# A change to a kernel

A Trainium2 kernel in raw Bass. Each change is traced through the code before it is run; then its result is given, and at the end why.

## The inputs

From the reference program:

~~~python
D_MODEL = 2048
BATCH = 1
SEQ = 512
DEPTH = 1
MEM_LEN = 256
MIX_W = D_MODEL
LRU_W = MIX_W // 4
LRU_BLOCKS = 4
LRU_CONV = 4
LRU_C = 8.0
ML_W = 3 * MIX_W // 8
ML_HEADS = 4
ML_DH = ML_W // ML_HEADS
ML_QKV_BLOCK = 4
ML_CONV = 4
ML_CHUNK = 128
MO_W = MIX_W - LRU_W - ML_W
MO_HEADS = 6
MO_DH = MO_W // MO_HEADS
MOBA_BLOCK = 256
MOBA_TOPK = 3
MOBA_Q_CHUNK = 16
XA_HEADS = 4
XA_DH = 128
XA_W = XA_HEADS * XA_DH
RMS_EPS = 1e-6
LN_EPS = 1e-5
NEG_INF = -1e30
SPLIT_SIZES = (LRU_W, LRU_W, ML_W, ML_W, ML_W, ML_HEADS, ML_HEADS, MO_W, MO_W, MO_W, MO_W)
IN_COLS = sum(SPLIT_SIZES)
SPLIT_POINTS = tuple(int(v) for v in np.cumsum(SPLIT_SIZES)[:-1])
N_MEM = 256
EPS = 1e-6
NEG = -1e30
POOL_WINDOWS = (2, 4, 8, 16)
POOL_GROUPS = 4
POOL_GW = D_MODEL // 8
POOL_W = POOL_GROUPS * POOL_GW
SWA_CONFIGS = ((128, 1), (512, 4), (2048, 16))
SWA_GROUPS = 3
SWA_HPG = 4
SWA_HEADS = SWA_GROUPS * SWA_HPG
HEAD_DIM = 128
SWA_QKV = SWA_HEADS * HEAD_DIM
BLK = 128
GLA_HEADS = 4
def setup_inputs(seed=0):
    out = dict(first_inputs(seed))
    for name, value in second_inputs(seed + 1).items():
        if name != "x":
            out[name + "_2"] = value
    return out
def setup_inputs(seed=0):
    import zlib
    import numpy as np
    out = dict(_drawn_inputs(seed))
    spreads = {}
    factors = {'lru_ba': 8.0,
     'lru_bx': 8.0,
     'ml_conv_b': 3.846,
     'ml_bi': 8.0,
     'ml_norm_g': 5.972,
     'xa_norm_g': 8.0,
     'mem_norm_g': 8.0,
     'g_mem_2': 8.0,
     'pool_scale_2': 21.849,
     'w_alpha_2': 4.757,
     'b_alpha_2': 8.0,
     'g_gla_2': 8.0,
     'w_br_swa_2': 3.183}
    for name, (base, spread) in spreads.items():
        noise = np.random.default_rng([zlib.crc32(name.encode()), seed]).standard_normal(out[name].shape)
        drawn = base * np.exp(spread * noise) if base else spread * noise
        out[name] = jnp.asarray(drawn.astype(out[name].dtype))
    for name, factor in factors.items():
        out[name] = (out[name] * factor).astype(out[name].dtype)
    return out
~~~

## The kernel

This version passes the check below. Parts that the changes do not touch are left out, as marked.

~~~python
from contextlib import ExitStack
import concourse.bass as bass
from concourse import mybir
ALU = mybir.AluOpType
ACT = mybir.ActivationFunctionType
AX = mybir.AxisListType.X
F32 = mybir.dt.float32
F32R = mybir.dt.float32r
U32 = mybir.dt.uint32
P = 128
T = 512
NT = T // P
D = 2048
KT = D // P
M = 256
# ... lines 16 to 29 left out
GLA_HEADS, GLA_DK, GLA_DV, GLA_CHUNK = 4, 128, 256, 64
# ... lines 31 to 37 left out
PHASES = [("kv", 32, 2), ("lru", 16, 8), ("ml", 36, 18), ("moba", 48, 24), ("wout", 32, 16),
# ... lines 39 to 72 left out
        self.sem, self.names = sem, names.split()
# ... lines 74 to 76 left out
class Chain:
    def __init__(self, eng, sem):
        self.eng, self.sem, self.base, self.n = eng, sem, 0, 0
# ... lines 80 to 83 left out
    def inc(self, ins):
        ins.then_inc(self.sem, 1)
        self.n += 1
    def enter(self, i, per):
        self.before = self.base + self.n
        self.per, self.base, self.n = per, self.before + i * per, 0
# ... lines 90 to 92 left out
def build(nc, a, out, stop=None):
    with ExitStack() as ctx:
        base = (nc.sbuf_base + 63) // 64 * 64
        place = [base]
        def take(size):
            at = place[0]
            place[0] += (size + 63) // 64 * 64
            return at
        def at(name, shape, offset, dt=F32):
            return nc.alloc_sbuf_tensor_at(name, shape, dt, offset=offset)
        def keep(name, shape, dt=F32):
# ... lines 104 to 106 left out
            return at(name, shape, take(n), dt)
        class Region:
            def __init__(self, *stretches):
                self.stretches = [list(s) for s in stretches]
            def __call__(self, name, shape, dt=F32):
# ... lines 112 to 115 left out
                for s in self.stretches:
                    if s[0] + n <= s[1]:
                        s[0] += n
                        return at(name, shape, s[0] - n, dt)
# ... lines 120 to 123 left out
        ht_hi = at("ht_hi", [P, KT, T], ht_hi_at, F32R)
        ht_lo = at("ht_lo", [P, KT, T], ht_lo_at, F32R)
# ... lines 126 to 128 left out
        xy_at = take(KT * T * 4)
        xy = at("xy", [P, KT, T], xy_at)
        kv1_at = take(8192)
        k1, v1 = at("k1", [P, 4, M], kv1_at), at("v1", [P, 4, 2, P], kv1_at + 4096)
        kv2_at = take(8192)
        k2, v2 = at("k2", [P, 4, M], kv2_at), at("v2", [P, 4, 2, P], kv2_at + 4096)
        dist = keep("dist", [P, T])
        ident = keep("ident", [P, P])
# ... lines 137 to 150 left out
        S = [psum(f"s{i}") for i in range(4)]
        TB = [psum("t0"), psum("t1")]
        def sem(name):
            return ctx.enter_context(nc.semaphore(name))
# ... lines 155 to 171 left out
        def wait(eng, ev, name, task=0):
            eng.wait_ge(ev.sem, ev.value(name, task))
        pro = Region((m_at, m_end))
        mem_tok = pro("mem_tok", [P, 4, D])
        x_t = at("x_t", [P, KT, T], m_at)
        stack = [pro(f"stack{i}", [P, P]) for i in range(3)]
        lru_wa, lru_wx = pro("lru_wa", [P, 4, P]), pro("lru_wx", [P, 4, P])
        x_tok = at("x_tok", [P, NT, D], xy_at)
# ... lines 180 to 182 left out
        unread = at("unread", [P, D], kv1_at)
        r_diag = at("r_diag", [P, 8, P], kv2_at)
        x_n = [at(f"x_n{i}", [P, T], kv2_at + 4096 + 2048 * i) for i in range(2)]
# ... lines 186 to 190 left out
        ml = Region((m_at, m_at + 27648), (m_at + 32768, m_end))
        mb = Region((m_at + 27648, m_at + 32768))
        m_up, m_uc = ml("m_up", [P, 3 + T]), ml("m_uc", [P, T])
        m_q, m_k = ml("m_q", [P, 4, T]), ml("m_k", [P, 3, T])
# ... lines 195 to 208 stand in the diff
        a_st = mo("a_st", [P, 12])
        a_strip = mo("a_strip", [P, T])
        nrm = Region((m_at, m_end))
# ... lines 212 to 215 left out
        b_l = [nrm("b_l0", [P, 1024]), at("b_l1", [P, 1024], m_at + 8192)]
# ... lines 217 to 221 left out
        gf_row = at("gf_row", [P, D], m_at)
        lr_at = m_at + 7 * 2048
        lr_raw, lr_w = at("lr_raw", [P, KT, 16], lr_at), at("lr_w", [P, KT * 32 + 96], lr_at + 1024, F32R)
        x3u = at("x3u", [P, NT, T], lr_at + 4096 + 64)
        n_diag = at("n_diag", [P, NT, P], o_at)
        g_vt = at("g_vt", [P, NT, GLA_HEADS * GLA_DV], xy_at)
# ... lines 228 to 239 stand in the diff
        e_th, e_tmp = [mg("e_th0", [P, T]), mg("e_th1", [P, T])], mg("e_tmp", [P, T])
        yh = at("yh", [P, 8, T], m_at, F32R)
        yl = at("yl", [P, 8, T], m_at + 16384, F32R)
        y_f = at("y_f", [P, 8, T], m_at + 16384)
# ... lines 244 to 255 left out
        p_w = at("p_w", [P, 4, 2, 2, P], kv1_at)
# ... lines 257 to 265 left out
        c_l = at("c_l", [P, 1024], kv1_at)
        c_pt = at("c_pt", [P, 2, T], kv1_at + 4096)
        x3t = at("x3t", [P, NT, D], m_at)
        g_row = at("g_row", [P, D], m_at + 32768)
        y_tok = at("y_tok", [P, NT, D], xy_at)
# ... lines 271 to 282 left out
        def need(eng, s, n):
            if ready(n):
                eng.wait_ge(s, n)
# ... lines 286 to 295 left out
        in_ss, in_root, in_rec, in_diag, r_rows, r_mem_kept = [sem(f"in_{n}") for n in "ss root rec diag rows mem_kept".split()]
# ... lines 297 to 301 left out
        mlg_pe, mlg_act, mlg_dve = events("mlg_pe", "gates g"), events("mlg_act", "ln rows gc"), \
            events("mlg_dve", "rows")
        ml_pe = events("ml_pe", "qk0 v0 qk1 v1 qk2 la0 lb0 v2 o0 la1 o1 sa0 sb0 sc0 lb1 num0 o2 sa1 sb1 sc1 num1 "
                       "y0 y1 y2")
        ml_act = events("ml_act", "th0 q0 th1 vt0 q1 th2 vt1 q2 o0 f0 d0 vt2 o1 f1 d1 o2 z0 z1 root z2")
# ... lines 307 to 312 stand in the diff
        gla_yd = events("gla_yd", "y0 y1")
        lr_in, lr_hi, lr_ready, glr_done, glr_kept = [sem(n) for n in "lr_in lr_hi lr_ready glr_done glr_kept".split()]
        gv_done, gv_act, gv_dve = sem("gv_done"), sem("gv_act"), sem("gv_dve")
# ... lines 316 to 326 left out
        ml_gate, ml_conv, ml_var = events("ml_gate", "rows"), sem("ml_conv"), sem("ml_var")
# ... lines 328 to 333 left out
        def m_ew(hh, kt, t, n=1):
# ... lines 335 to 345 left out
        BANKS = [S, [proj[0], proj[1], TB[0], TB[1]]]
        VB = [[TB[0], TB[1], proj[0], proj[1]], S]
        MEM_V, MEM_K, X_BANK = [proj, S[0:2]], [TB, S[2:4]], [proj[0], proj[1], TB[0], TB[1]]
# ... lines 349 to 351 left out
        def gla_kv(c):
            bank = (S[1], S[2], S[3], TB[1])[2 * (c % 2) + c // 4]
# ... lines 354 to 364 left out
        def stack_rows(eng, s, part=slice(None)):
            rows, r = [], 0
            for name, n in STACKS[s]:
                rows.append((name, r, n))
                r += n
            for name, r, n in rows[part]:
# ... lines 371 to 374 left out
        def _(sp):
            def half(b, j, src, n=P, ks=8, off=0, s=None):
                slot = j % RING
                if s is None:
                    need(sp, lo_done, th(b, j) - RING)
# ... lines 380 to 393 left out
            def kv_rows(j):
                need(sp, lo_done, j + 1 - RING)
# ... lines 396 to 429 left out
            for pair in range(ML_PAIRS):
                for u in range(9):
                    c = (C_ML_U, C_ML_O, C_ML_Z)[u // 3] + 384 * pair + P * (u % 3)
                    unit(H4["ml"], 18 * pair + 2 * u, w1, c)
# ... lines 434 to 465 left out
            def merge_loads(name, w_branch, branch):
# ... lines 467 to 469 left out
                def body(b, i, last=False):
                    for t in range(4):
                        if t < 3 or not last:
                            gate(b, 2 + 3 * t, i * 4 + (t + 1))
                        half(b, 4 + 3 * t if t < 3 or not last else 11, w_branch[:, bass.ds((i * 4 + t + 1) * P - P, P)])
# ... lines 475 to 542 left out
        def _(pe):
            def bank_wait(b, q):
                need(pe, bank_free[q % 2], b + q // 2)
            def accumulate(b, j, dst, kts, kk, hi, lo, cols, first, last, fresh=None, done=True, step=1, part=False):
                slot = j % RING
                pe.wait_ge(lo_done, th(b, j))
                for n, kt in enumerate(kts):
# ... lines 550 to 554 left out
                    for m, (w, x) in enumerate(((wh, hi), (wh, lo), (wl, hi))):
                        ins = pe.matmul(dst, w, x[:, kt, c0:c1], start=first and n == 0 and m == 0,
                                        stop=last and n == len(kts) - 1 and m == 2)
# ... lines 558 to 572 left out
            def transposes(dst, srcs):
                for n, src in enumerate(srcs):
                    k, m = src.shape
                    ins = pe.transpose(dst[0:m, n * P:n * P + k], src, ident[0:k, 0:k])
# ... lines 577 to 580 left out
            def params(dst, stacks):
                at_col = 0
                for s in stacks:
                    n = sum(x[1] for x in STACKS[s])
                    ins = pe.transpose(dst[:, at_col:at_col + n], stack[s][0:n, :], ident[0:n, 0:n])
# ... lines 586 to 629 left out
            for n in range(WARM):
                pe.transpose(S[3][:, n % NT * P:n % NT * P + P], ident[:], ident[:])
# ... lines 632 to 681 left out
            qb = Q2["ml"]
            for pr in range(ML_PAIRS):
                def signal(ins, name):
                    assert ml_pe.names.index(name) == order[0], name
                    order[0] += 1
                    ins.then_inc(ml_pe.sem, 1)
                order = [0]
                h0, q0 = 18 * pr, 9 * pr
                def ml_unit(u, behind={}):
                    unit(H4["ml"], h0 + 2 * u, qb, q0 + u, behind=behind)
                def ml_qkv(x):
# ... lines 693 to 701 left out
                    for m, src in enumerate((m_uc[:], m_uc[:], m_up[:, 3:3 + T])):
                        ins = pe.matmul(S[m][:], m_bd[:, m, x, :], src, start=True, stop=True)
                    signal(ins, f"qk{x}")
                def ml_v(x):
# ... lines 706 to 708 left out
                    signal(transposes(TB[0], blocks(m_hf[:, x * T:(x + 1) * T])), f"v{x}")
                def ml_o(x):
# ... lines 711 to 717 left out
                    signal(transposes(TB[(1, 0, 0)[x]], blocks((m_uc, m_up, m_uc)[x][:, 3 * (x % 2):3 * (x % 2) + T])), f"o{x}")
                def ml_rows(hh):
                    h = 2 * pr + hh
                    if hh:
                        wait(pe, ml_act, "d0", pr)
# ... lines 723 to 734 stand in the diff
                    wait(pe, ml_dve, "k2", pr)
                    wait(pe, ml_act, "q2", pr)
                    for name, bank, parts in (("a", (S[0], S[2]), ((0, 0),)), ("b", (S[1], S[3]), ((1, 0), (3, 384))),
                                              ("c", (S[2], TB[1]), ((2, 0),))):
# ... lines 739 to 749 left out
                        signal(ins, f"s{name}{hh}")
                def ml_num(hh):
# ... lines 752 to 756 left out
                    signal(ins, f"num{hh}")
                def ml_y():
                    wait(pe, ml_dve, "hn", pr)
                    for x in range(3):
                        signal(transposes(S[x], [m_hr[:, c, x * P:(x + 1) * P] for c in range(NT)]), f"y{x}")
                ml_unit(0, {} if pr else {2: lambda: lru_gates(LRU_BLOCKS - 1)})
                if pr == 0:
                    wait(pe, ml_gate, "rows")
# ... lines 765 to 776 left out
                if pr == 0:
                    wait(pe, mlg_act, "rows")
                    transposes(TB[1], blocks(m_g)).then_inc(mlg_pe.sem, 1)
# ... lines 780 to 803 left out
            def probs_t(n, l, geo, ts):
                offs = [sum(g[1] for g in geo[:t]) * P for t in range(NT)]
                for t in ts:
# ... lines 807 to 809 left out
                    transposes(TB[t % 2], [l[:, offs[t] + x * P:offs[t] + (x + 1) * P] for x in range(geo[t][1])]
# ... lines 811 to 819 left out
            def v_t(y, v):
                pe.wait_ge(*y)
                transposes(TB[0], blocks(v)).then_inc(att_vt, 1)
            def tok(t):
                return lambda b: t[:, b * P:(b + 1) * P]
            def moba_head(b, qb, i, last=False):
# ... lines 826 to 833 left out
                unit(b, 6, qb, 3, behind={1: moba_scores} if last else {
                    1: moba_scores, 11: lambda: moba_probs(i, (0, 1)), 14: lambda: moba_probs(i, (2, 3))})
                if not last:
# ... lines 837 to 884 left out
            def xa_probs(h, ts):
                n = (A_XA + h) * 4
                for t in ts:
# ... lines 888 to 890 left out
                    transposes(TB[t % 2], [b_l[h % 2][:, (2 * t + blk) * P:(2 * t + blk + 1) * P] for blk in range(2)]
# ... lines 892 to 914 left out
            token_sums(Z_X1 + KT, n_acc, TB[1])
# ... lines 916 to 990 left out
            for blk in range(2):
                for t in range(NT):
                    ins = v_rows(blk, t, [KT - 2, KT - 1])
# ... lines 994 to 1001 stand in the diff
                for p2 in range(4):
                    o = (S[0], TB[0])[p2 // 2]
                    c0 = (p2 % 2) * 256
# ... lines 1005 to 1018 left out
            def gla_scores(i):
                wait(pe, gla_dve, "kk", i)
                transposes(TB[0], blocks(g_kk)).then_inc(gla_pe.sem, 1)
# ... lines 1022 to 1033 left out
            def low_rank():
                pe.wait_ge(lr_ready, 1)
                pe.wait_ge(gv_act, 2)
                narrow(TB[1][:], lr_w, 32, HT_H2).then_inc(glr_done, 1)
            for i in range(GLA_HEADS):
                last = i == GLA_HEADS - 1
# ... lines 1040 to 1043 left out
                else:
                    unit(b, 0, qb, 0, fresh=HT_H2, among=low_rank)
                    pe.wait_ge(gv_dve, 2)
                    pe.wait_ge(glr_kept, 1)
# ... lines 1048 to 1051 left out
                unit(b, 4, qb, 2, among=(lambda: gla_scores(i)) if last else None)
                if last:
# ... lines 1054 to 1058 left out
                if last:
# ... lines 1060 to 1062 left out
            def merge(name, yh0, behind=None):
# ... lines 1064 to 1068 left out
                def four(i, begun=True, last=False):
                    b, qb = i * 3 + b0, i * 4 + q0
                    for t in range(4):
                        if t < 3 or not last:
# ... lines 1073 to 1075 left out
                        if t < 3 or not last:
                            branch(b, 4 + 3 * t, qb, 2 * t + 1, proj[1])
                        else:
                            branch(b, 11, qb, 2 * t + 1, TB[0])
# ... lines 1080 to 1114 left out
            def swa_probs(i, x):
# ... lines 1116 to 1119 left out
                transposes(TB[x % 2], [w_l[:, c:c + P] for c in range(c0, c1, P)]).then_inc(swa_pe.sem, 1)
# ... lines 1121 to 1234 left out
        def _(act):
# ... lines 1236 to 1284 left out
            for kt in range(KT):
# ... lines 1286 to 1296 left out
                if 12 <= kt < 14:
                    act.wait_ge(in_rec, 1)
                    for t in range(4 * kt - 48, 4 * kt - 44):
                        act.activation(r_diag[:, t, :], ident[:], ACT.Copy, scale=r_in[:, t:t + 1]).then_inc(in_diag, 1)
# ... lines 1301 to 1374 left out
            for pr in range(ML_PAIRS):
                order = [0]
                def signal(ins, name):
                    assert ml_act.names.index(name) == order[0], name
                    order[0] += 1
                    ins.then_inc(ml_act.sem, 1)
# ... lines 1381 to 1425 left out
                def ml_far(hh):
                    wait(act, mlg_act, "gc")
                    wait(act, ml_pe, f"la{hh}", pr)
# ... lines 1429 to 1460 left out
                if pr == 0:
                    wait(act, mlg_dve, "rows")
# ... lines 1463 to 1465 left out
                if pr == 0:
                    wait(act, mlg_pe, "g")
                    act.activation(m_gc[:], TB[1][:].rearrange("p (c n) -> p c n", n=P), ACT.Copy).then_inc(mlg_act.sem, 1)
# ... lines 1469 to 1504 left out
            def copies(n, pt, geo):
                for t, (b0, nb) in enumerate(geo):
                    act.wait_ge(att_p, n * 4 + t + 1)
                    act.activation(pt[:, b0:b0 + nb, t * P:(t + 1) * P], TB[t % 2][:, 0:nb * P].rearrange("p (b n) -> p b n", n=P),
# ... lines 1509 to 1512 left out
            def moba_head(b, i, begun, last=False):
# ... lines 1514 to 1522 left out
                act.activation(a_vt[:], TB[0][:], ACT.Copy).then_inc(att_vc, 1)
# ... lines 1524 to 1528 left out
                if last:
# ... lines 1530 to 1589 left out
            def xa_copies(h, ts):
                for t in ts:
                    act.wait_ge(att_p, (A_XA + h) * 4 + t + 1)
                    act.activation(b_pt[:, t * M:(t + 1) * M], TB[t % 2][:, 0:M], ACT.Copy).then_inc(att_c, 1)
# ... lines 1594 to 1601 left out
            act.activation(x_r, TB[1][:, 0:16].rearrange("p (t c) -> p t c", c=4)[:, :, 0], ACT.Sqrt, scale=1.0 / D,
                           bias=eps_rms).then_inc(norm_root, 1)
            act.dma_start(gf_row[:], a["final_norm_g"].rearrange("(o d) -> o d", o=1).to_broadcast([P, D])).then_inc(gf_in, 16)
# ... lines 1605 to 1631 left out
            def x2_square(g, t):
                act.wait_ge(x2_t, 4 * g + t + 1)
                need(act, x2_sq, 4 * g + t)
                act.activation(n_t0[:], S[t][:], ACT.Square, accum_out=n_ss[:, 4 * t + g:4 * t + g + 1]).then_inc(x2_sq, 1)
            def x3_square(g, t):
                act.wait_ge(x3_kept, 4 * g + t + 1)
                need(act, x2_sq3, 4 * g + t)
# ... lines 1639 to 1667 left out
            act.wait_ge(x2_ms, 1)
            act.activation(small[:, 40:48], small[:, 40:48], ACT.Sqrt).then_inc(x2_root, 1)
            act.wait_ge(lr_in, 16)
# ... lines 1671 to 1678 stand in the diff
            def v_kept(blk):
                for t in range(2):
                    act.wait_ge(gv_done, 4 * blk + t + 1)
                    act.activation(g_vt[:, t, blk * T:blk * T + T], VB[blk][t][:], ACT.Copy, scale=r_h2[:, t:t + 1]
                                   ).then_inc(gv_act, 1)
            for k in range(KT):
                ahead(H4["gv"], k + 2, 1)
                if k == KT - 2:
# ... lines 1687 to 1692 stand in the diff
                b0, q0 = H4[name], Q2[name]
                def gate(b, j, q, n, t):
                    unit_in(b, j + 1)
                    need(act, bank_free[1], q)
# ... lines 1697 to 1699 left out
                def four(i, last=False):
                    b = i * 3 + b0
                    for t in range(4):
                        if t < 3 or not last:
# ... lines 1704 to 1719 left out
            def gla_root(i):
                wait(act, gla_pe, "o", i)
                for p2 in range(4):
                    o = (S[0], TB[0])[p2 // 2][:, (p2 % 2) * 256:(p2 % 2) * 256 + 256]
# ... lines 1724 to 1729 left out
            def gla_kkt(i):
                wait(act, gla_pe, "kk", i)
                act.activation(g_kkt[:], TB[0][:].rearrange("p (c n) -> p c n", n=P), ACT.Copy).then_inc(gla_kkt_done, 1)
            def gla_logs(i):
                act.wait_ge(gla_zp, i + 1)
# ... lines 1735 to 1740 left out
            def gla_exps(i):
                act.wait_ge(gla_bc, i + 1)
                link.inc(act.activation(g_e[:], g_b[:], ACT.Exp, scale=1.0 / 16))
                link.inc(act.activation(g_y[:], g_b[:], ACT.Exp, scale=-1.0 / 16))
                link.inc(act.activation(g_x[:], g_x[:], ACT.Exp, scale=1.0 / 16))
                act.activation(g_dec[i % 2], g_b[:].rearrange("p (c n) -> p c n", n=64)[:, :, 63], ACT.Exp,
                               scale=1.0 / 16).then_inc(gla_ex, 1)
            for i in range(GLA_HEADS):
                last = i == GLA_HEADS - 1
# ... lines 1750 to 1759 left out
                else:
                    ahead(b, 2)
# ... lines 1762 to 1767 stand in the diff
                else:
                    gla_gate(i, 0)
# ... lines 1770 to 1772 left out
                if not last:
# ... lines 1774 to 1815 left out
            def swa_copy(i, x):
                wait(act, swa_pe, f"p{x}", i)
                c0, c1 = SWA_SETS[x]
                act.activation(w_pt[:, x % 2, 0:c1 - c0], TB[x % 2][:, 0:c1 - c0], ACT.Copy).then_inc(swa_act.sem, 1)
# ... lines 1820 to 1823 left out
            def swa_head(b, i, before):
                for g in range(SWA_GROUPS + 1):
# ... lines 1826 to 1843 left out
                    act.activation(w_vt[:, g, :], TB[0][:], ACT.Copy).then_inc(att_vc, 1)
# ... lines 1845 to 1880 left out
            def merge_sm_gate(b, qb, i, t, x):
                unit_in(b, 5 * t + 1 + 2 * x)
                need(act, bank_free[x], qb + 2 * t)
# ... lines 1884 to 1938 left out
            act.dma_start(g_row[:], a["g_post_2"][0:1, :].to_broadcast([P, D])).then_inc(g_row_in, 16)
            def y2_squares(fb, t):
                need(act, y2_act, 4 * fb + t)
# ... lines 1942 to 1965 left out
            link(act.activation(y_v, eps_rms.to_broadcast([P, 4]), ACT.Sqrt))
# ... lines 1967 to 1970 left out
        def _(dve):
            link = Chain(dve, dve_chain)
            MUL, ADD, SUB, MAX, MIN = ALU.mult, ALU.add, ALU.subtract, ALU.max, ALU.min
# ... lines 1974 to 1990 left out
            def mem_low(k):
                dve.wait_ge(mem_hi, k + 1)
                dve.scalar_tensor_tensor(ht_lo[:, k, 0:M], S[k % 2][:, 0:M], col("mem_norm_g", k),
                                         ht_hi[:, k, 0:M].bitcast(F32), MUL, SUB).then_inc(mem_ready[0], 1)
            def mem_both(k):
# ... lines 1996 to 1998 left out
                dve.scalar_tensor_tensor(ht_lo[:, k, M:T], src, col("g_mem", k), ht_hi[:, k, M:T].bitcast(F32), MUL, SUB
# ... lines 2000 to 2024 left out
            def mem_keys(x):
                for b, bank in enumerate(MEM_K[x]):
                    rows = r_mem[:, M * x:M * x + M].rearrange("p (o n) -> p o n", o=1).to_broadcast([P, 2, M])
                    ins = dve.tensor_tensor((k1, k2)[x][:, 2 * b:2 * b + 2, :], bank[:].rearrange("p (h n) -> p h n", n=M),
                                            rows, MUL)
# ... lines 2030 to 2041 left out
            def low(t, base, ht0, k):
                dve.wait_ge(norm_hi, ht0 + k + 1)
                dve.wait_ge(norm_t, base + k + 1)
                dve.tensor_tensor(ht_lo[:, k, :], t[k % 2][:], ht_hi[:, k, :].bitcast(F32), SUB).then_inc(ht_ready, 1)
# ... lines 2046 to 2065 left out
            link.inc(dve.memset(mlg_w[:, KT * 16:].bitcast(F32), 0.0))
# ... lines 2067 to 2082 left out
            def lru_back(qb, i):
# ... lines 2084 to 2087 left out
                link.inc(dve.tensor_scalar(l_a[:], l_q[:], -1.0, 1.0, MUL, ADD))
                dve.scalar_tensor_tensor(l_s[:], l_q[:], 2.0, l_q[:], SUB, MUL).then_inc(lru_dve.sem, 1)
# ... lines 2090 to 2096 left out
            lru_front(H4["lru"], Q2["lru"], 0)
            dve.wait_ge(mlg_hi, 1)
            hi8 = mlg_w[:, 0:KT * 16].rearrange("p (k n) -> p k n", n=16)
            dve.tensor_tensor(hi8[:, :, 8:16], mlg_raw[:], hi8[:, :, 0:8].bitcast(F32), SUB).then_inc(mlg_ready, 1)
            link.inc(dve.tensor_tensor(gate_sel[0:16, :], ident[0:16, 0:8], ident[0:16, 8:16], ADD))
            link.inc(dve.memset(m_g[:], 0.0))
            link.inc(dve.tensor_scalar(m_neg[:], dist[:, T - P:T], 0.0, -1e30, ALU.is_lt, MUL))
            block_of = dist[:, T - P:T].rearrange("p (b o) -> p b o", o=4)[:, :, 0:1].to_broadcast([P, 32, 4])
            mask4 = m_bdmask[:].rearrange("p (b o) -> p b o", o=4)
            link(dve.tensor_scalar(mask4, block_of, 0.0, None, ALU.is_le))
            link(dve.scalar_tensor_tensor(mask4, block_of, -3.0, mask4, ALU.is_ge, MUL))
            def ml_blocks(pr):
                for m in range(3):
                    for x in range(3):
                        src = m_wd[:, m, 3 * pr + x:3 * pr + x + 1, :].to_broadcast([P, 32, 4])
                        link.inc(dve.tensor_tensor(m_bd[:, m, x, :].rearrange("p (b o) -> p b o", o=4), src, mask4, MUL))
# ... lines 2113 to 2122 left out
            dve.tensor_copy(gate_rows[0:16, :], S[3][0:16, :]).then_inc(ml_gate.sem, 1)
            lru_back(LRU_BLOCKS - 1 + Q2["lru"], LRU_BLOCKS - 1)
            wait(dve, lru_dve, "y", LRU_BLOCKS - 1)
            phase_end()
            link.inc(dve.memset(m_q[64:P, 1, :], 0.0))
# ... lines 2128 to 2133 stand in the diff
                order = [0]
                def signal(ins, name):
                    assert ml_dve.names.index(name) == order[0], name
                    order[0] += 1
                    ins.then_inc(ml_dve.sem, 1)
# ... lines 2139 to 2142 left out
                def ml_conv_silu(x):
# ... lines 2144 to 2148 left out
                    conv(m_uc[:], m_up, lambda j: par[:, PARAM["ml_conv_w"] + 6 * j + k:PARAM["ml_conv_w"] + 6 * j + k + 1],
                         col("ml_conv_b", k)).then_inc(ml_conv, 1)
                    wait(dve, ml_act, f"th{x}", pr)
                    signal(dve.scalar_tensor_tensor(m_uc[:], m_hf[:, x * T:(x + 1) * T], 1.0, m_uc[:], ADD, MUL), f"uc{x}")
                def ml_kv(x):
                    wait(dve, ml_pe, f"qk{x}", pr)
                    signal(dve.tensor_scalar(m_k[:, x, :], S[1][:], 0.5 * ML_DH ** -0.5, None, MUL), f"k{x}")
                    signal(dve.tensor_copy(m_hf[:, x * T:(x + 1) * T], S[2][:]), f"v{x}")
                def ml_ot(x):
                    wait(dve, ml_pe, f"o{x}", pr)
                    t0 = four(TB[(1, 0, 0)[x]][:])
                    if x == 0:
                        ins = dve.tensor_scalar(m_h[:, :, 0, 0:P], t0, 1.0, 0.5, ADD, MUL)
                    elif x == 1:
                        link.inc(dve.tensor_scalar(m_h[:, :, 0, P:ML_DH], t0[:, :, 0:64], 1.0, 0.5, ADD, MUL))
# ... lines 2164 to 2166 left out
                    signal(ins, f"ot{x}")
                def ml_weights(hh):
                    wait(dve, ml_act, f"d{hh}", pr)
                    for name, bank, at0, n in (("a", (S[0], S[2]), 0, T), ("b", (S[1], S[3]), T, T),
                                               ("c", (S[2], TB[1]), 2 * T, T // 2)):
                        wait(dve, ml_pe, f"s{name}{hh}", pr)
                        e = m_e[hh][:, at0:at0 + n]
                        signal(dve.tensor_tensor(e, bank[hh][:, 0:n], e, MUL), f"e{name}{hh}")
                def ml_heads(hh):
# ... lines 2176 to 2180 left out
                    for x in range(2):
                        ins = dve.scalar_tensor_tensor(dd[:, 2 * x:2 * x + 2], dens[x], -1.0, m_gc[:, 2 * x:2 * x + 2, k0],
                                                       MUL, MAX)
                        if x == 0:
                            link.inc(ins)
                    link(ins)
                    for x in range(2):
                        ins = dve.tensor_tensor(dd[:, 2 * x:2 * x + 2], dd[:, 2 * x:2 * x + 2], dens[x], MAX)
                        if x == 0:
                            link.inc(ins)
                    link(ins)
                    link(dve.reciprocal(dd, dd))
                    for t in range(NT):
                        h = m_h[:, t, hh, :]
                        ins = dve.scalar_tensor_tensor(h, m_out(hh, t)[:, 0:ML_DH], dd[:, t:t + 1], h, MUL, MUL)
                        if t < NT - 1:
                            link.inc(ins)
                    signal(ins, f"h{hh}")
                def ml_spread(hh):
                    wait(dve, ml_dve, f"h{hh}", pr)
                    dve.wait_ge(dve_chain, link.base + link.n)
                    for t in range(NT):
                        ins = dve.bn_stats(m_sm[:, 6 * t:6 * t + 6], m_h[:, t, hh, :])
                        if t < NT - 1:
                            link.inc(ins)
                    link(ins)
                    for t in range(NT):
                        ins = dve.bn_aggr(m_mv[:, 2 * t + hh, :], m_sm[:, 6 * t:6 * t + 6])
                        if t < NT - 1:
                            link.inc(ins)
# ... lines 2211 to 2219 left out
                if pr == 0:
                    wait(dve, mlg_act, "ln")
                    link(dve.scalar_tensor_tensor(r_f[0:4, :], r_f[0:4, :], 0.0, r_b[0:4, :], MIN, SUB))
                    for c in range(NT):
                        cc = slice(c * P, (c + 1) * P)
                        link(dve.tensor_tensor_scan(r_b[0:4, cc], ones[0:4, :], r_f[0:4, cc],
                                                    r_b[0:4, c * P - 1:c * P] if c else 0.0, MUL, ADD))
                    link(dve.tensor_tensor(m_g[0:4, :], r_ig[0:4, :], r_b[0:4, :], SUB))
# ... lines 2228 to 2233 stand in the diff
                wait(dve, ml_pe, "v2", pr)
                ml_ot(0)
                ml_ot(1)
# ... lines 2237 to 2250 left out
                for k in range(8):
                    h = m_h[:, k // 2, k % 2, :]
                    ins = dve.tensor_scalar(h, h, m_mv[:, k, 0:1], rs[:, k:k + 1], SUB, MUL)
                    if k < 7:
                        link.inc(ins)
                signal(ins, "hn")
                ml_z(2)
                for x in range(3):
# ... lines 2259 to 2263 left out
                    if x < 2:
                        link.inc(ins)
                signal(ins, "y")
# ... lines 2267 to 2311 left out
            def lows(x, ht0, scale, tiles=range(KT)):
                for k in tiles:
                    dve.wait_ge(norm_hi, ht0 + k + 1)
                    hi = ht_hi[:, k, :].bitcast(F32)
                    if scale is None:
                        ins = dve.tensor_tensor(ht_lo[:, k, :], x[:, k, :], hi, SUB)
                    else:
                        ins = dve.scalar_tensor_tensor(ht_lo[:, k, :], x[:, k, :], scale, hi, MUL, SUB)
# ... lines 2320 to 2337 left out
            def x1_lows(ks):
                for k in ks:
                    dve.wait_ge(norm_hi, HT_X1 + k + 1)
                    dve.scalar_tensor_tensor(ht_lo[:, k, :], xy[:, k, :], col("xa_norm_g", k), ht_hi[:, k, :].bitcast(F32),
                                             MUL, SUB).then_inc(ht_ready, 1)
# ... lines 2343 to 2356 left out
            def rounded(y, hi, lo, y_from):
                dve.wait_ge(yh_hi, y_from)
                dve.tensor_tensor(lo, y, hi.bitcast(F32), SUB).then_inc(yh_ready, 1)
# ... lines 2360 to 2385 left out
            link.inc(dve.memset(lr_w[:, KT * 32:].bitcast(F32), 0.0))
# ... lines 2387 to 2393 left out
            def u_low(k):
                dve.wait_ge(norm_hi, HT_U + k + 1)
                dve.scalar_tensor_tensor(ht_lo[:, k, :], xy[:, k, :], col("g_pre", k), ht_hi[:, k, :].bitcast(F32),
                                         MUL, SUB).then_inc(ht_ready, 1)
# ... lines 2398 to 2420 left out
            for t in range(NT):
                dve.tensor_scalar(n_diag[:, t, :], ident[:], r_h2[:, t:t + 1], None, MUL).then_inc(h2_diag, 1)
            dve.wait_ge(lr_hi, 1)
            hi16 = lr_w[:, 0:KT * 32].rearrange("p (k n) -> p k n", n=32)
            dve.tensor_tensor(hi16[:, :, 16:32], lr_raw[:], hi16[:, :, 0:16].bitcast(F32), SUB).then_inc(lr_ready, 1)
# ... lines 2426 to 2428 left out
            for c in range(1, 4):
                link.inc(dve.tensor_copy(g_mask[:, c, :], gm))
            link.inc(dve.memset(g_at[:], 0.0))
# ... lines 2432 to 2449 left out
                dve.scalar_tensor_tensor(t[k % 2][:], xy[:, k, :], col("g_pre", k), n_rstd[:], MUL, MUL).then_inc(norm_t, 1)
                if k:
                    low(t, KT, HT_H2, k - 1)
# ... lines 2453 to 2459 stand in the diff
                dve.sem_inc(bank_free[x], 1)
            def gla_state(i):
                wait(dve, gla_pe, "kv", i)
# ... lines 2463 to 2471 left out
            def gla_y(i):
# ... lines 2473 to 2475 left out
                for p2 in range(4):
                    o = (S[0], TB[0])[p2 // 2][:, (p2 % 2) * 256:(p2 % 2) * 256 + 256]
                    ins = dve.tensor_scalar(g_o[:, p2, :], o, g_rs[:, p2:p2 + 1], None, MUL)
                    if p2 < 3:
                        link.inc(ins)
                ins.then_inc(gla_dve.sem, 1)
            def gla_tiles(i):
# ... lines 2483 to 2486 left out
                for x in range(2):
                    wait(dve, gla_act, f"hi{x}", i)
                    y = y_f[:, 2 * i + x, :]
                    dve.tensor_tensor(yl[:, 2 * i + x, :], y, yh[:, 2 * i + x, :].bitcast(F32), SUB).then_inc(yh_ready, 1)
            def gla_decay(i):
                dve.wait_ge(gla_ln, i + 1)
                link(dve.scalar_tensor_tensor(g_x[:], g_x[:], 0.0, g_e[:], MIN, SUB))
                for h in range(2):
                    tt = slice(h * 256, h * 256 + 256)
                    link.inc(dve.tensor_tensor_scan(g_b[:, tt], g_keep[:], g_x[:, tt], 0.0, MUL, ADD))
                dve.wait_ge(dve_chain, link.base + link.n)
                b8 = g_b[:].rearrange("p (c n) -> p c n", n=64)
                dve.tensor_tensor(g_x[:].rearrange("p (c n) -> p c n", n=64), b8[:, :, 63:64].to_broadcast([P, 8, 64]),
                                  b8, SUB).then_inc(gla_bc, 1)
            gla_decay(0)
            for i in range(GLA_HEADS):
                last = i == GLA_HEADS - 1
# ... lines 2504 to 2512 left out
                if i:
                    gla_y(i - 1)
                    if last:
# ... lines 2516 to 2521 stand in the diff
                wait(dve, gla_dve, "kt", i)
                dve.sem_inc(bank_free[1], 1)
                dve.sem_inc(gla_dve.sem, 1)
                if last:
# ... lines 2526 to 2528 left out
                wait(dve, gla_pe, "at", i)
                dve.copy_predicated(g_at[:], g_mask[:].bitcast(U32), four(S[0][:])).then_inc(gla_dve.sem, 1)
                if last:
# ... lines 2532 to 2540 left out
            def merged(n, b, qb, t, first, j=None):
# ... lines 2542 to 2544 left out
                src = proj[1] if j is None else TB[0]
# ... lines 2546 to 2567 left out
            link(dve.tensor_tensor(three, far, ident[:].rearrange("p (c i) -> p c i", c=4), MUL))
            link(dve.tensor_reduce(own, apart, AX, ADD))
            link(dve.tensor_scalar(three, far, own, None, SUB))
# ... lines 2571 to 2573 left out
            link(dve.tensor_scalar(t, t, ROUND, 16.0, SUB, MUL))
# ... lines 2575 to 2577 left out
            link(dve.tensor_copy(apart.rearrange("p (s c t) -> p s c t", s=8, c=4), ident[:].rearrange("p (c t s) -> p s c t", c=4, t=4)))
            link(dve.tensor_reduce(sums, apart.rearrange("p (n t) -> p n t", t=4), AX, ADD))
            link(dve.tensor_copy(w_fwd[:].rearrange("p (n b) -> p n b", b=4),
                                 sums.rearrange("p (n o) -> p n o", o=1).to_broadcast([P, 32, 4])))
            link(dve.tensor_copy(apart.rearrange("p (c s b) -> p c s b", s=8, c=4), ident[:].rearrange("p (s c b) -> p c s b", c=4, b=4)))
            link(dve.tensor_reduce(sums, apart.rearrange("p (n b) -> p n b", b=4), AX, ADD))
            link(dve.tensor_copy(w_bwd[:].rearrange("p (c t s) -> p c t s", c=4, t=4),
                                 sums.rearrange("p (c o s) -> p c o s", c=4, o=1).to_broadcast([P, 4, 4, 8])))
            link(dve.tensor_reduce(w_mod4, ident[:].rearrange("p (s b) -> p b s", b=4), AX, ADD))
            link(dve.tensor_reduce(w_sel[:, 0:16], ident[:].rearrange("p (n s) -> p n s", s=8), AX, ADD))
# ... lines 2588 to 2597 left out
            def swa_logits(i, g):
                slope = swa_slopes[:, bass.ds(i + 4 * g, 1)]
                if g:
                    wait(dve, swa_pe, f"s{g}", i)
                    lt = w_l[:, SWA_COLS[g]:SWA_COLS[g + 1]].rearrange("p (b m) -> p b m", b=4)
                    strip = (w_strip4, w_strip16)[g - 1][:].rearrange("p (o m) -> p o m", o=1).to_broadcast([P, 4, P])
# ... lines 2604 to 2612 left out
            def swa_shares(i):
                wait(dve, swa_act, "e2", i)
                dve.tensor_tensor(w_spread[:, 0:64].rearrange("p (t n) -> p t n", t=4),
                                  w_far.rearrange("p (o n) -> p o n", o=1).to_broadcast([P, 4, 16]),
                                  w_part8.rearrange("p (t o) -> p t o", o=1).to_broadcast([P, 4, 16]), MUL).then_inc(swa_dve.sem, 1)
                wait(dve, swa_pe, "natural", i)
                sel = w_sel[:].rearrange("p (n b) -> p n b", b=4)
                of4 = w_mod4.rearrange("p (o b) -> p o b", o=1).to_broadcast([P, 16, 4])
# ... lines 2621 to 2623 left out
                top2 = w_top.rearrange("p (o t) -> p o t", o=1).to_broadcast([P, 2, 4])
# ... lines 2625 to 2627 left out
                link(dve.tensor_tensor(w_wt[:, 0:4], w_top, w_near[:, 0:4], SUB))
                dve.tensor_tensor(wt2, top2, nat[:, 0], SUB).then_inc(swa_dve.sem, 1)
                wait(dve, swa_act, "w", i)
                link.inc(dve.tensor_tensor(w_den[:, 0:4], w_near[:, 4:8], w_wt[:, 0:4], MUL))
# ... lines 2632 to 2634 left out
                top3 = w_top.rearrange("p (o t) -> p o t", o=1).to_broadcast([P, 3, 4])
# ... lines 2636 to 2638 left out
                dve.tensor_tensor(w_spread[:, 64:96].rearrange("p (b n) -> p b n", b=4),
                                  w_a[:, 4:12].rearrange("p (o n) -> p o n", o=1).to_broadcast([P, 4, 8]),
                                  w_mod4.rearrange("p (b o) -> p b o", o=1).to_broadcast([P, 4, 8]), MUL).then_inc(swa_dve.sem, 1)
            def swa_classes(i):
                wait(dve, swa_pe, "back", i)
                sel = w_sel[:, 0:32].rearrange("p (n t) -> p n t", t=4)
                of8 = w_part8.rearrange("p (o t) -> p o t", o=1).to_broadcast([P, 8, 4])
# ... lines 2646 to 2811 left out
~~~

## The check

Each version is built for the chip and then run in the instruction-level simulator with its race detector on. The run must end, and the outputs must be finite and agree with the reference within bounds. A version can fail by a data race, a semaphore race, a deadlock, NaN or inf, wrong values, a read of memory that it has not written, or a refusal by the build. The simulator fills memory that was never written with NaN and refuses most reads of bytes that still belong to an earlier tile. The race detector takes semaphore waits and drains, with what follows from them, as order. Queue order serves between TensorE's matmuls and transposes, except in the row-tile case below; on another engine it does not order a compute instruction's write after an earlier compute instruction's read, whatever the distance. It also counts as data races, when nothing orders them, two engines on one PSUM bank and 32-partition quadrant, reads included; two matmuls from different row tiles of one tiling mode into one bank and quadrant; and two Pool instructions in which different Q7 cores both read or both write the same 16 partitions, the cores being counted from each operand's start partition. A wait on an engine's compute instruction covers its earlier compute instructions. Most reads of SBUF or PSUM bytes last written under another tensor's name are refused, padding included.

## Change 1, to the kernel above

~~~diff
--- before.py
+++ after.py
@@ -195,14 +195,16 @@
         m_h = ml("m_h", [P, NT, 2, ML_DH])
         m_e = [at("m_e0", [P, 1280], xy_at + 10 * 2048), ml("m_e1", [P, 1280])]
         m_bd = mb("m_bd", [P, 3, 3, P])
-        m_neg = mb("m_neg", [P, P])
+        m_neg = mb("m_neg", [P, P], F32R)
         m_v = ml("m_v", [P, NT, 2, ML_DH + 1])
         m_sm = ml("m_sm", [P, 72])
+        i_r = ml("i_r", [P, P], F32R)
         m_wd, m_bdmask = at("m_wd", [P, 3, 6, 4], xy_at + 7 * 2048), at("m_bdmask", [P, P], xy_at + 8 * 2048)
         mr = Region((xy_at + 10 * 2048, xy_at + 16 * 2048))
         r_ig, r_f, r_b, r_r = [mr(f"r_{n}", [P, T]) for n in "ig f b r".split()]
         m_g, m_gc = mr("m_g", [P, T]), mr("m_gc", [P, NT, P])
-        m_vc = m_uc
+        r_sp = at("r_sp", [P, T], xy_at + 13 * 2048, F32R)
+        r_fh = at("r_fh", [P, T], xy_at + 11 * 2048, F32R)
         mo = Region((m_at, m_end))
         a_v, a_q, a_k, a_vt, a_z = [mo(f"a_{n}", [P, T]) for n in "v q k vt z".split()]
         a_l, a_pt = mo("a_l", [P, 1280]), mo("a_pt", [P, NT, T])
@@ -228,12 +230,12 @@
         gl = Region((kv1_at, kv1_at + 8192), (m_at + 32768, m_end), (xy_at + 16384, xy_at + 32768))
         g_kkt, g_at, g_mask = [gl(f"g_{n}", [P, NT, P]) for n in "kkt at mask".split()]
         g_keep = gl("g_keep", [P, T // 2])
-        g_wh = gl("g_wh", [32, P])
+        g_wh, g_wr = gl("g_wh", [96, P]), gl("g_wr", [96, P], F32R)
         g_st = gl("g_st", [P, 7, GLA_DV])
         g_z = gl("g_z", [P, 2, T])
         g_o = at("g_o", [P, NT, GLA_DV], gl.stretches[2][0])
         g_kt, g_kk, g_x, g_b, g_e, g_y, g_qt = [gl(f"g_{n}", [P, T]) for n in "kt kk x b e y qt".split()]
-        g_lr = gl("g_lr", [32, T])
+        g_lr = gl("g_lr", [96, T], F32R)
         g_dec = [small[:, 20:28], small[:, 28:36]]
         g_sq, g_rs = small[:, 36:40], small[:, 44:48]
         mg = Region((m_at + 32768, m_end))
@@ -307,6 +309,7 @@
         ml_dve = events("ml_dve", "uc0 k0 v0 uc1 k1 v1 uc2 k2 v2 ot0 ot1 ea0 eb0 ec0 h0 ot2 ea1 eb1 ec1 h1 hn y")
         gla_pe = events("gla_pe", "kk at kv o ot")
         gla_wh, gla_zp, gla_ln, gla_bc, gla_ex = [sem(f"gla_{n}") for n in "wh zp ln bc ex".split()]
+        gla_w_hi, gla_w_split, mlg_split = sem("gla_w_hi"), sem("gla_w_split"), sem("mlg_split")
         gla_act = events("gla_act", "z0 z1 sq root hi0 hi1")
         gla_kkt_done, gla_qt = sem("gla_kkt_done"), sem("gla_qt")
         gla_dve = events("gla_dve", "kt kk at st o")
@@ -723,12 +726,13 @@
                     elif pr:
                         wait(pe, ml_dve, "h1", pr - 1)
                     else:
-                        wait(pe, ml_gate, "rows")
-                    signal(pe.matmul(S[3][:], ident[0:4, h:h + 1].to_broadcast([4, P]), r_r[0:4, :],
-                                     start=True, stop=True), f"la{hh}")
+                        pe.wait_ge(mlg_split, 2)
+                    pe.matmul(S[3][:], i_r[32:36, 32 + h:33 + h].to_broadcast([4, P]), r_sp[32:36, :], start=True, stop=False)
+                    signal(pe.matmul(S[3][:], i_r[64:68, 64 + h:65 + h].to_broadcast([4, P]), r_sp[64:68, :],
+                                     start=False, stop=True), f"la{hh}")
                 def ml_mask(hh):
                     wait(pe, ml_act, f"f{hh}", pr)
-                    signal(pe.matmul(S[3][:].rearrange("p (c n) -> p c n", n=P), ident[:],
+                    signal(pe.matmul(S[3][:].rearrange("p (c n) -> p c n", n=P), i_r[:],
                                      m_neg[:].rearrange("p (c n) -> p c n", c=1).to_broadcast([P, NT, P]),
                                      start=False, stop=True, skip_group_check=True), f"lb{hh}")
                 def ml_scores(hh):
@@ -994,8 +998,8 @@
                     if blk == 0 or t < NT - 1:
                         ins.then_inc(gv_done, 1)
             def gla_z(i):
-                pe.wait_ge(gla_wh, 32 * i + 32)
-                pe.matmul(S[3][:], g_wh[:], g_lr[:], start=True, stop=True).then_inc(gla_zp, 1)
+                pe.wait_ge(gla_w_split, i + 1)
+                pe.matmul(S[3][:], g_wr[:], g_lr[:], start=True, stop=True).then_inc(gla_zp, 1)
             def gla_o(i):
                 wait(pe, gla_dve, "st", i)
                 v = g_vt[:, :, i * GLA_DV:(i + 1) * GLA_DV]
@@ -1671,8 +1675,12 @@
             act.activation(lr_w[:, 0:KT * 32].rearrange("p (k n) -> p k n", n=32)[:, :, 0:16], lr_raw[:], ACT.Copy
                            ).then_inc(lr_hi, 1)
             def wh_load(i):
-                for r in range(2):
+                need(act, gla_w_split, i)
+                for r in range(6):
                     act.dma_start(g_wh[16 * r:16 * r + 16, :], a["w_alpha_2"][0][:, i * P:(i + 1) * P]).then_inc(gla_wh, 16)
+            def wh_high(i):
+                act.wait_ge(gla_wh, 96 * i + 96)
+                act.activation(g_wr[:], g_wh[:], ACT.Copy).then_inc(gla_w_hi, 1)
             wh_load(0)
             act.wait_ge(r_pe, 1)
             act.activation(n_rstd[:], S[3][:], ACT.Copy).then_inc(r_kept, 1)
@@ -1687,6 +1695,7 @@
                     v_kept(0)
                 act.wait_ge(norm_t, KT + k + 1)
                 act.activation(ht_hi[:, k, :], nt["t"][k % 2][:], ACT.Copy).then_inc(norm_hi, 1)
+            wh_high(0)
             v_kept(1)
             act.wait_ge(x3_out, 64)
             def merge(name, branch, parts=("first", "rest")):
@@ -1762,6 +1771,8 @@
                     gla_logs(0)
                     gla_exps(0)
                     ahead(b, 4)
+                if not last:
+                    wh_high(i + 1)
                 if last:
                     gla_kkt(i)
                     gla_gate(i, 0)
@@ -2128,6 +2139,7 @@
             link.inc(dve.memset(m_q[0:64, 2, :], 0.0))
             link.inc(dve.memset(m_up[:, 0:3], 0.0))
             link.inc(dve.memset(m_v[:, :, :, ML_DH:ML_DH + 1], 1.0))
+            link.inc(dve.tensor_copy(i_r[:], ident[:]))
             dve.wait_ge(dve_chain, link.base + link.n)
             hb, qb = H4["ml"], Q2["ml"]
             for pr in range(ML_PAIRS):
@@ -2228,6 +2240,9 @@
                     link(dve.tensor_tensor_scan(r_r[0:4, :], m_g[0:4, :], m_g[0:4, :], 0.0, MAX, MAX))
                     link(dve.tensor_scalar(r_r[0:4, :], r_r[0:4, :], -1.0, None, MUL))
                     dve.tensor_tensor(r_ig[0:4, :], r_r[0:4, :], r_b[0:4, :], SUB).then_inc(mlg_dve.sem, 1)
+                    link(dve.tensor_copy(r_fh[0:4, :], r_r[0:4, :]))
+                    dve.tensor_copy(r_sp[32:36, :], r_fh[0:4, :].bitcast(F32)).then_inc(mlg_split, 1)
+                    dve.tensor_tensor(r_sp[64:68, :], r_r[0:4, :], r_fh[0:4, :].bitcast(F32), SUB).then_inc(mlg_split, 1)
                 ml_kv(1)
                 ml_conv_silu(2)
                 ml_kv(2)
@@ -2453,7 +2468,14 @@
             low(t, KT, HT_H2, KT - 1)
             v_kept(1)
             dve.wait_ge(glr_done, 1)
-            dve.tensor_copy(g_lr[:], TB[1][0:32, :]).then_inc(glr_kept, 1)
+            link.inc(dve.tensor_copy(g_lr[0:32, :], TB[1][0:32, :]))
+            link(dve.tensor_copy(g_lr[64:96, :], TB[1][0:32, :]))
+            dve.tensor_tensor(g_lr[32:64, :], TB[1][0:32, :], g_lr[0:32, :].bitcast(F32), SUB).then_inc(glr_kept, 1)
+            def w_split(i):
+                dve.wait_ge(gla_w_hi, i + 1)
+                need(dve, gla_zp, i)
+                dve.tensor_tensor(g_wr[64:96, :], g_wh[64:96, :], g_wr[64:96, :].bitcast(F32), SUB).then_inc(gla_w_split, 1)
+            w_split(0)
             def gla_gate(i, x):
                 wait(dve, gla_act, f"z{x}", i)
                 link(dve.scalar_tensor_tensor(g_z[:, x, :], g_z[:, x, :], 1.0, proj[x][:], ADD, MUL))
@@ -2516,6 +2538,8 @@
                         wait(dve, gla_pe, "ot", i - 1)
                     else:
                         gla_tiles(i - 1)
+                if not last:
+                    w_split(i + 1)
                 unit_in(b, 3)
                 dve.tensor_tensor(g_kt[:], proj[1][:], g_y[:], MUL).then_inc(gla_dve.sem, 1)
                 link(dve.tensor_tensor(g_kk[:], proj[1][:], g_x[:], MUL))
~~~

### Trace

1. The diff, hunk by hunk.
- `m_neg` becomes F32R. New `i_r` [128,128] F32R in `ml`. `r_sp` F32R at xy_at+13·2048 and `r_fh` F32R at xy_at+11·2048. `m_vc` is removed.
- `g_wh` goes from [32,P] to [96,P]. New `g_wr` [96,P] F32R. `g_lr` goes from [32,T] to [96,T] F32R.
- New semaphores `gla_w_hi`, `gla_w_split`, `mlg_split`.
- PE `ml_rows`: the wait on `ml_gate "rows"` becomes `mlg_split >= 2`. One K=4 matmul becomes two into `S[3]`, with operands at partitions 32:36 and 64:68. `ml_mask` uses `i_r`.
- PE `gla_z`: waits on `gla_w_split >= i+1` and does a K=96 matmul `g_wr`×`g_lr`.
- ACT `wh_load`: waits on `gla_w_split >= i`, then 6 DMAs. New `wh_high` copies `g_wh` to `g_wr`.
- ACT calls `wh_high(0)`, and `wh_high(i+1)` inside the head loop.
- DVE copies `ident` into `i_r`.
- DVE writes `r_fh` and the two parts of `r_sp`.
- DVE writes `g_lr` in three parts. New `w_split`, with a call `w_split(0)`.
- DVE calls `w_split(i+1)` inside the head loop.

2. Where do `r_sp` and `r_fh` lie? `mr` starts at xy_at+10·2048 and each [P,T] fp32 tile is 2048 B. So `r_ig` takes slot 10, `r_f` slot 11, `r_b` slot 12 and `r_r` slot 13. `r_fh` therefore aliases `r_f`, and `r_sp` aliases `r_r`.
- Is `r_f` still needed? Its last printed reader is the scan into `r_b`, issued through `link(...)` before the `r_fh` write.
- `r_sp` is written at partitions 32:36 and 64:68, while `r_r` is read at 0:4. The bytes are disjoint.
- PE reads `r_sp[32:36]` and `r_sp[64:68]`, exactly what DVE writes under that name.
- `m_e0` covers slots 10 to 12.5 (5120 B), so `r_sp` survives for h=1..3. It does overlap `r_fh`. ACT writes it after `wait(act, ml_pe, "la0")`, which follows `mlg_split >= 2`, which follows both reads of `r_fh`. That wait chain orders the overwrite.

3. DVE neighbours of the new lines. `link(tensor_copy(r_fh, r_r))` reads `r_r`, which was written under `link`. The `__call__` of `Chain` is left out; its use elsewhere is increment followed by wait. The next two instructions read `r_fh` after that link and write different partitions. The SUB takes both inputs from partition 0, so its inputs start in one quadrant. `mlg_split` reaches 2 once, under `if pr == 0`, and the wait is for the full count.

4. The removed wait on `ml_gate "rows"`. It guarded DVE's copy `gate_rows <- S[3]` against PE overwriting `S[3]`. The new wait is on a later DVE instruction, and a wait covers that engine's earlier instructions. The line `if pr == 0: wait(pe, ml_gate, "rows")` also remains. Nothing is lost here.

5. Can the new wait deadlock? The `r_sp` writes come before `ml_kv(1)` on DVE and need only `mlg_act "ln"`, `ml_kv(0)` and the earlier items. In the `ml_pe` order, `la0` comes after `qk2`. `qk2` needs `uc2`, which DVE produces after `ml_kv(1)`. So `mlg_split` is already 2 when PE arrives, and no cycle forms.

6. The two matmuls into `S[3]`, h=0.
- First: lhsT `i_r[32:36, 32:33]` broadcast to [4,128], rhs `r_sp[32:36]`, start=True.
- Second: lhsT `i_r[64:68, 64:65]`, rhs `r_sp[64:68]`, start=False.
- The values are right. Column 32+h selects row 32+h (the hi part of `r_r[h]`), column 64+h selects the lo part, and their sum is `r_r[h]`.
- The Trainium skill, "TensorE: Matmul & The Clock Gate", states that a matmul's row tile follows the start partition of its operands, and that small-K matmuls in distinct row groups run concurrently. With K=4 at partitions 32 and 64, these are row tiles 1 and 2 of the same 32-row mode.
- Both write all 128 partitions × 512 columns of `S[3]`, so the same bank and all four quadrants.
- Does anything order them? The first matmul carries no `then_inc`, and no wait stands between the two lines. Only `signal` is attached, and it sits on the second.
- The Trainium skill, "PSUM — Partial Sum Buffer", says different row tiles cannot access one bank at the same time and that software must synchronise them. The check excludes queue order across row tiles and counts exactly this pair as a race.
- The old code had one matmul at partition 0. The pair is new and unordered on every schedule, first at pr=0, hh=0.

7. `ml_mask`. It waits on `ml_act "f0"`, which follows ACT's wait on `la0`, so it is ordered after both matmuls. `i_r` is written before `dve.wait_ge(dve_chain, ...)`, and PE's later waits on `ml_dve` cover that write. `m_neg` is written by DVE as F32R, and both operands are F32R. The value -1e30 stays finite after rounding.

8. Operand legality at build. Start partitions 32 and 64 are on the allowed grid, and lhsT and rhs start at the same partition. F32R operands are written by compute engines with an F32R output; `g_wh` stays F32 so the ACT-issued DMAs do not cast. Whether the build accepts a broadcast F32R lhsT, or K=96, the Trainium skill does not say. A leftover use of `m_vc` would fail the build, but no printed line uses it.

9. Space. `ml` grows by 512 B for `i_r`. `gl` grows by 512 B for `g_wr`, since partition counts do not change the bytes per partition. The first `gl` stretch holds 3·2048 + 1024 + 512 + 512 = 8192 B, exactly its 8192, so later placements do not move. `m_end` is left out, so the `ml` total cannot be formed.

10. GLA weights.
- `wh_load(i)` adds 96 to `gla_wh`, and `wh_high(i)` waits for 96·i+96: 96, 192, 384 for i=0,1,3. These are full counts.
- Reloading `g_wh` waits for `gla_w_split >= i`. That covers DVE's read in `w_split(i-1)` and, through `gla_w_hi`, ACT's read.
- `w_split(i)` waits for `gla_w_hi >= i+1` and `gla_zp >= i`, and both of its inputs start at partition 64.
- Is `wh_high(i+1)` ordered after `gla_z(i)` reads `g_wr`? `gla_logs(i)` waits for `gla_zp >= i+1`. For i=0 it stands just above the call. For later heads its position is left out.

11. GLA values. Rows 0:32 of `TB[1]` are the two 16-row parts of lr.
- Rows 0:32 give W_hi·lr_hi, rows 32:64 give W_hi·lr_lo, and rows 64:96 give W_lo·lr_hi. That is the three-term split.
- The SUB reads `g_lr[0:32]` after the `link` on the following copy, which covers the earlier one.
- It has one PSUM input and one SBUF input, both at partition 0. PE's wait on `glr_kept` covers all three writes.
- The calls of `gla_z` and the later `wh_load` calls are left out, so a cycle there cannot be traced.

12. Weighing. The row-tile pair of step 6 is certain on every schedule and is met in the mLSTM phase, before any GLA code runs. A build refusal, from the F32R broadcast operand or `ml` space, would come earlier but is not shown by any printed line. The GLA ordering questions come later and are only possible. The forecast is a data race: a PSUM bank conflict between the two `la0` matmuls in `S[3]`.

Verdict before the run: it fails with a data race (chance of passing: 9 in 100).

### Result

The version failed with a data race.

~~~text
PsumBankConflict: PSUM bank conflict (core 0): PE WRITE(s3) and the earlier PE WRITE(s3) both use PSUM bank 5, partitions 0-31, and nothing orders them: the earlier instruction is PE instruction #1378 and engine PE is only synchronized with PE instructions through #1315. PSUM collision: two Tensor Engine matmuls from different row tiles (stationary operands at SBUF partitions 32 and 64, tiling mode 32x128) write the same PSUM bank quadrant (partitions 0-127 and 0-127) without ordering. The PE array runs different row tiles of one tiling mode concurrently; on trn2 this is NRT error 1004 (PSUM_COLLISION) at 4 or more fp32 columns per matmul and silently wrong sums at 1-2 columns.
Prior Instruction I-3073 :  PE Matmult wait:S[mlg_split]>=2 out=[dt.float32@s3_set:[[512, 128], [1, 512]]] in=[dt.float32r@r_sp_115_set+16384:[[512, 4], [1, 512]], dt.float32r@i_r_106_set+4128:[[128, 4], [0, 128]]] start_tensor_calc=True stop_tensor_calc=False tile_size=(32, 128) tile_position=(32, 0) 
Current Instruction I-3074 :  PE Matmult out=[dt.float32@s3_set:[[512, 128], [1, 512]]] in=[dt.float32r@r_sp_115_set+32768:[[512, 4], [1, 512]], dt.float32r@i_r_106_set+8256:[[128, 4], [0, 128]]] start_tensor_calc=False stop_tensor_calc=True tile_size=(32, 128) tile_position=(64, 0)  update:S[ml_pe]++1
~~~

## Trying a fix

Step 6 found it: instructions I-3073 and I-3074 are the `la0` pair, row tiles 32 and 64 into `s3`, bank 5. PE is synchronized only through #1315, before #1378. A repair can make the second matmul wait for the first one's own completion.

~~~diff
--- before.py
+++ after.py
@@ -311,4 +311,5 @@
         gla_wh, gla_zp, gla_ln, gla_bc, gla_ex = [sem(f"gla_{n}") for n in "wh zp ln bc ex".split()]
         gla_w_hi, gla_w_split, mlg_split = sem("gla_w_hi"), sem("gla_w_split"), sem("mlg_split")
+        ml_la_hi = sem("ml_la_hi")
         gla_act = events("gla_act", "z0 z1 sq root hi0 hi1")
         gla_kkt_done, gla_qt = sem("gla_kkt_done"), sem("gla_qt")
@@ -728,5 +729,7 @@
                     else:
                         pe.wait_ge(mlg_split, 2)
-                    pe.matmul(S[3][:], i_r[32:36, 32 + h:33 + h].to_broadcast([4, P]), r_sp[32:36, :], start=True, stop=False)
+                    pe.matmul(S[3][:], i_r[32:36, 32 + h:33 + h].to_broadcast([4, P]), r_sp[32:36, :], start=True, stop=False
+                              ).then_inc(ml_la_hi, 1)
+                    pe.wait_ge(ml_la_hi, h + 1)
                     signal(pe.matmul(S[3][:], i_r[64:68, 64 + h:65 + h].to_broadcast([4, P]), r_sp[64:68, :],
                                      start=False, stop=True), f"la{hh}")
~~~

Each head increments `ml_la_hi` once, and `h = 2 * pr + hh` makes the wait count `h + 1` exact, so the second matmul starts after the first completes. The wait depends only on an earlier PE instruction, so it adds no cycle. The accumulation is unchanged. One more semaphore is used, with the total not printed. The later GLA handshakes rest partly on left-out calls and could still hide a fault; the traced counts favour a pass. Chance of passing: 80 in 100.

The patched version passed the check.

The run confirms that no race or deadlock remains in the simulator, and that the unchanged GLA handshakes and the extra semaphore pass; the patched version was not run on a chip. The patch cures the fault: the second matmul waits on the first one's own increment. It gives up only the unsafe overlap of the two row tiles, and both halves of the split stay. No other printed place shows such a pair.

## Why change 1 failed

The rule, from the Trainium skill, "PSUM — Partial Sum Buffer": different row tiles may not use one bank at the same time, and software must synchronise them. Before the change, `ml_rows` issued one matmul for each `la{hh}`, so there was no pair to order, and `ml_mask` writes `S[3]` only after waiting on `ml_act` `f{hh}`.

A chip would be harmed too (not run): each matmul writes 512 fp32 columns, for which that page gives error 1004.

The trace in hindsight. Step 6 decided it and holds. The failing run settles step 8's doubts about the build and the leftover `m_vc`, and step 9's doubt about `ml` space: the kernel built. That run stopped before the GLA code; the patched version leaves that code alone and passes, so the open ordering and cycle questions of steps 10 and 11 are closed in the simulator. Steps 3 (`Chain.__call__`), 9, 10 and 11 rested on left-out lines. Step 2's ordering of `m_e0` after `la0` assumed an ACT write that is not printed.

To carry over. When a change issues several small-K matmuls into one PSUM bank and quadrant, accumulating or not, compare the operands' start partitions: different row tiles of one tiling mode can run concurrently, and queue order does not keep them apart. A wait on the earlier matmul's completion orders them; placing the operands in one row tile, using one matmul that spans all the rows, or writing to another bank or quadrant avoids the pair.
